# A change to a kernel

A Trainium2 kernel in Tile. Each change is traced through the code before it is run; then its result is given, and at the end why.

## The inputs

From the reference program:

~~~python
D_MODEL = 2048
BATCH = 1
SEQ = 256
DEPTH = 2
N_A_LAYERS = DEPTH // 2
N_B_LAYERS = DEPTH - N_A_LAYERS
SSD_EXPAND = 2
SSD_D_INNER = SSD_EXPAND * D_MODEL
SSD_HEAD_DIM = 64
SSD_N_HEADS = SSD_D_INNER // SSD_HEAD_DIM
SSD_N_GROUPS = 8
SSD_HEADS_PER_GROUP = SSD_N_HEADS // SSD_N_GROUPS
SSD_D_STATE = 128
SSD_CONV_W = 4
SSD_CHUNK = 256
SSD_BC_DIM = SSD_N_GROUPS * SSD_D_STATE
SSD_CONV_DIM = SSD_D_INNER + 2 * SSD_BC_DIM
SSD_IN_DIM = SSD_D_INNER + SSD_CONV_DIM + SSD_N_HEADS
DIL_PATTERNS = ((128, 1), (512, 4), (2048, 16))
DIL_N_GROUPS = len(DIL_PATTERNS)
DIL_HEADS = 8
DIL_HEAD_DIM = 128
DIL_Q_WIDTH = DIL_N_GROUPS * DIL_HEADS * DIL_HEAD_DIM
DIL_OUT_WIDTH = DIL_HEADS * DIL_HEAD_DIM
DIL_IN_DIM = DIL_Q_WIDTH + DIL_OUT_WIDTH
DIL_KV_DIM = 2 * DIL_Q_WIDTH
DIL_BLOCK = 128
DEEPNORM_ALPHA = (2 * DEPTH) ** 0.25
DEEPNORM_BETA = (8 * DEPTH) ** -0.25
LN_EPS = 1e-5
RMS_EPS = 1e-5
kernel_name = "hybrid_yoco_ssd_dilated_alibi_deepnorm"
def setup_inputs(seed: int = 0) -> dict:
    key = jax.random.key(seed)
    ks = jax.random.split(key, 20)
    f32 = jnp.float32
    nA, nB, D = N_A_LAYERS, N_B_LAYERS, D_MODEL
    nrm = lambda k, shp, sc: jax.random.normal(k, shp, f32) * sc
    dt0 = jnp.exp(jax.random.uniform(ks[8], (nA, SSD_N_HEADS), f32,
                                     np.log(1e-3), np.log(1e-1)))
    return {
        "x": nrm(ks[0], (BATCH, SEQ, D), 1.0),
        "c": nrm(ks[1], (BATCH, D), 1.0),
        "ada_w": nrm(ks[2], (DEPTH, D, 3 * D), 0.1 * D ** -0.5),
        "ada_b": nrm(ks[3], (DEPTH, 3 * D), 0.01),
        "ln_g": 1.0 + nrm(ks[4], (DEPTH, D), 0.01),
        "ln_b": nrm(ks[5], (DEPTH, D), 0.01),
        "a_in_w": nrm(ks[6], (nA, D, SSD_IN_DIM), D ** -0.5),
        "a_conv_w": nrm(ks[7], (nA, SSD_CONV_W, SSD_CONV_DIM), SSD_CONV_W ** -0.5),
        "a_conv_b": nrm(ks[9], (nA, SSD_CONV_DIM), 0.01),
        "a_dt_bias": dt0 + jnp.log(-jnp.expm1(-dt0)),
        "a_A_log": jnp.log(jax.random.uniform(ks[10], (nA, SSD_N_HEADS), f32, 1.0, 16.0)),
        "a_D": 1.0 + nrm(ks[11], (nA, SSD_N_HEADS), 0.01),
        "a_norm_g": 1.0 + nrm(ks[12], (nA, SSD_D_INNER), 0.01),
        "a_out_w": nrm(ks[13], (nA, SSD_D_INNER, D), DEEPNORM_BETA * SSD_D_INNER ** -0.5),
        "kv_w": nrm(ks[14], (D, DIL_KV_DIM), D ** -0.5),
        "b_in_w": nrm(ks[15], (nB, D, DIL_IN_DIM), D ** -0.5),
        "b_out_w": nrm(ks[16], (nB, DIL_OUT_WIDTH, D), DEEPNORM_BETA * DIL_OUT_WIDTH ** -0.5),
    }
def setup_inputs(seed=0):
    import zlib
    import numpy as np
    out = dict(_drawn_inputs(seed))
    spreads = {}
    factors = {'ada_b': 6.572, 'ln_g': 4.032, 'ln_b': 3.886, 'a_conv_b': 8.0, 'a_D': 8.0, 'a_norm_g': 8.0}
    for name, (base, spread) in spreads.items():
        noise = np.random.default_rng([zlib.crc32(name.encode()), seed]).standard_normal(out[name].shape)
        drawn = base * np.exp(spread * noise) if base else spread * noise
        out[name] = __import__('jax').numpy.asarray(drawn.astype(out[name].dtype))
    for name, factor in factors.items():
        out[name] = (out[name] * factor).astype(out[name].dtype)
    return out
~~~

## The kernel

This version passes the check below. Lines that stand in the diff are not repeated here, as marked.

~~~python
from contextlib import ExitStack
import numpy as np
import concourse.bass as bass
import concourse.tile as tile
from concourse import mybir
from concourse._compat import with_exitstack
F32 = mybir.dt.float32
F32R = mybir.dt.float32r
I32 = mybir.dt.int32
AF = mybir.ActivationFunctionType
ALU = mybir.AluOpType
AX = mybir.AxisListType
PSUM = bass.MemoryType.PSUM
DRAM = bass.MemoryType.DRAM
P = 128
L = 256
D = 2048
KT = D // P
DI = 4096
G = 8
HPG = 8
NH = 64
H = 8
NG = 3
ALPHA = 4.0 ** 0.25
EPS = 1e-5
# ... lines 27 to 43 stand in the diff
    wp = ctx.enter_context(tc.tile_pool(name="wp", bufs=3))
    act = ctx.enter_context(tc.tile_pool(name="act", bufs=2))
# ... lines 46 to 52 stand in the diff
    nc.sync.dma_start(cc, cst)
    def pv(name):
        a, b = OFF[name]
        return prm[:, a:b]
# ... lines 57 to 68 stand in the diff
        hi = wp.tile([P, 1024], F32R, name="whi")
        S.activation(hi, raw, AF.Copy)
# ... lines 71 to 91 stand in the diff
            for k in range(2):
                kt = 2 * q + k
                for b in range(2):
                    h_, l_ = ahi(kt)[:, b * P:b * P + P], alo(kt)[:, b * P:b * P + P]
# ... lines 96 to 101 stand in the diff
        V.tensor_tensor(dst_lo, val, dst_hi.bitcast(F32), op=ALU.subtract)
    magic = cons.tile([P, 2], I32, name="magic")
    V.memset(magic, 0x5F3759DF)
    def rsqrt(v, tag):
        y = sm.tile([P, 2], F32, name=tag + "y")
        sh = sm.tile([P, 2], I32, name=tag + "s")
        V.tensor_scalar(sh, v.bitcast(I32), 1, None, op0=ALU.logical_shift_right)
        V.tensor_tensor(y.bitcast(I32), magic, sh, op=ALU.subtract)
        t = sm.tile([P, 2], F32, name=tag + "t")
        for _ in range(4):
            V.tensor_tensor(t, y, y, op=ALU.mult)
# ... lines 113 to 161 stand in the diff
        pa = cA.enter_context(tc.tile_pool(name="pa", bufs=1))
        y = [pa.tile([P, 4, L], F32, name=f"y{g}") for g in range(G)]
        dtT = pa.tile([P, 2, NH], F32, name="dtT")
# ... lines 165 to 191 stand in the diff
            V.scalar_tensor_tensor(e, vv, -1.0, vv, op0=ALU.mult, op1=ALU.max)
            S.activation(e, e, AF.Exp, scale=-1.0)
            s_ = pe.tile([64, L], F32, name="s_", bufs=1)
            V.tensor_scalar(s_, e, 2.0, None, op0=ALU.add)
            V.reciprocal(s_, s_)
            V.tensor_tensor(s_, s_, e, op=ALU.mult)
            V.tensor_tensor(e, s_, s_, op=ALU.mult)
            q_ = pe.tile([64, L], F32, name="q_", bufs=1)
            V.tensor_scalar(q_, e, 2.0 / 17, 2.0 / 15, op0=ALU.mult, op1=ALU.add)
            for n in (13, 11, 9, 7, 5, 3, 1):
                V.tensor_tensor(q_, q_, e, op=ALU.mult)
                V.tensor_scalar(q_, q_, 2.0 / n, None, op0=ALU.add)
            V.tensor_tensor(q_, q_, s_, op=ALU.mult)
            dtc = pe.tile([64, L], F32, name="dtc", bufs=1)
            V.scalar_tensor_tensor(dtc, vv, 0.0, q_, op0=ALU.max, op1=ALU.add)
            ea = pe.tile([64, 1], F32, name="ea", bufs=1)
            S.activation(ea, pv("alog")[:64], AF.Exp)
            ac = pe.tile([64, L], F32, name="ac", bufs=1)
            V.tensor_scalar(ac, dtc, ea, -1.0, op0=ALU.mult, op1=ALU.mult)
            aT = pe.tile([P, 2, NH], F32, name="aT", bufs=1)
            for src, dst in ((dtc, dtT), (ac, aT)):
                pt = aux.tile([P, 512], F32, name="aux")[:, :128].rearrange("p (b h) -> p b h", b=2)
                for b in range(2):
                    T.transpose(pt[:, b, :], src[:, b * P:b * P + P], ident[:64, :64])
                V.tensor_copy(dst, pt)
            pc = aux.tile([P, 512], F32, name="aux")[:, :128].rearrange("p (b h) -> p b h", b=2)
            T.matmul(pc[:, 0, :], tri, aT[:, 0, :], start=True, stop=True)
            T.matmul(pc[:, 1, :], ones, aT[:, 0, :], start=True, stop=False)
            T.matmul(pc[:, 1, :], tri, aT[:, 1, :], start=False, stop=True)
            V.tensor_copy(cumT, pc)
            pr = aux.tile([P, 512], F32, name="aux")[:64, :L]
            for b in range(2):
                T.transpose(pr[:, b * P:b * P + P], cumT[:, b, :], ident)
# ... lines 225 to 232 stand in the diff
                S.activation(acc, ps, AF.Identity, bias=pv("convb")[:, ct:ct + 1], scale=w[:, 3:4])
                for j in (2, 1, 0):
                    o = 3 - j
# ... lines 236 to 253 stand in the diff
                T.matmul(pcb[:, 256:384], bm[:, P:L], cm_[:, P:L], start=True, stop=True)
                cb = px.tile([P, 384], F32, name="cb")
                V.tensor_tensor(cb, pcb, cbmask, op=ALU.mult)
                segs = []
                for w in range(2):
                    h0 = g * HPG + 4 * w
                    cbc = px.tile([P, 4, L], F32, name="cbc")
                    nc.sync.dma_start(cbc, bass.AP(tensor=cumd.tensor, offset=cumd.offset + h0 * L,
                                                   ap=[[0, P], [L, 4], [1, L]]))
# ... lines 263 to 302 stand in the diff
                        T.matmul(pss[:, b:b + 1], sq[:, i, b * P:b * P + P], ones[:, 0:1],
# ... lines 304 to 335 stand in the diff
            for b in range(2):
                V.bn_aggr(mv[:, b, :], st[b])
            ve = sm.tile([P, 2], F32, name="ve", bufs=1)
            V.tensor_scalar(ve, mv[:, :, 1], EPS, None, op0=ALU.add)
            r = rsqrt(ve, "l")
            nb = sm.tile([P, 2], F32, name="nb", bufs=1)
            V.scalar_tensor_tensor(nb, mv[:, :, 0], -1.0, r, op0=ALU.mult, op1=ALU.mult)
# ... lines 343 to 414 stand in the diff
                nm = sm.tile([P, 1], F32, name="nm")
                V.tensor_reduce(nm, sc, axis=AX.XY, op=ALU.max, negate=True)
                den = sm.tile([P, 1], F32, name="den")
                S.activation(sc, sc, AF.Exp, bias=nm, accum_out=den)
# ... lines 419 to 425 stand in the diff
                    if g == 1:
# ... lines 427 to 454 stand in the diff
            cs_ = slice(512 * c, 512 * c + 512)
            S.activation(u[b][:, cs_], u[b][:, cs_], AF.Identity, bias=nb[:, b:b + 1], scale=r[:, b:b + 1])
            V.tensor_tensor(u[b][:, cs_], u[b][:, cs_], lnt[:, 0, cs_], op=ALU.mult)
            V.tensor_tensor(u[b][:, cs_], u[b][:, cs_], lnt[:, 1, cs_], op=ALU.add)
            nc.sync.dma_start(out[b * P:b * P + P, cs_], u[b][:, cs_])
def _cm(v):
    return v.reshape(-1, P).T
def _pieces(w, ncol=512, k=2):
    K_, N_ = w.shape
    a = w.reshape(K_ // (P * k), k, P, N_ // ncol, ncol)
    return np.ascontiguousarray(a.transpose(3, 0, 2, 1, 4)).reshape(N_ // ncol, K_ // (P * k), P, k * ncol)
def _dt(w):
    a = np.zeros((2, 8, P, P), w.dtype)
    a[..., :64] = w.reshape(2, 8, P, 64)
    return a.transpose(0, 2, 1, 3).reshape(2, P, 1024)
def _layout(x, c, ada_w, ada_b, ln_g, ln_b, a_in_w, a_conv_w, a_conv_b, a_dt_bias,
            a_A_log, a_D, a_norm_g, a_out_w, kv_w, b_in_w, b_out_w):
    f = np.float32
# ... lines 473 to 480 stand in the diff
    put("dsk", _cm(np.repeat(a_D[0], 64)))
    put("dtb", a_dt_bias[0][:, None])
    put("alog", a_A_log[0][:, None])
    put("lng", _cm(ln_g[0]))
    put("lnb", _cm(ln_b[0]))
    cst = np.zeros((P, NCONST), f)
    i = np.arange(P)
    cst[:, CI:CI + 128] = np.eye(P)
# ... lines 489 to 510 stand in the diff
def kernel(**inputs):
    import concourse.bacc as _bacc
    import concourse.tile as _tile
    from concourse import mybir as _mybir
    from concourse.bass_utils import run_bass_kernel_spmd as _run
    laid = _layout(**{k: np.asarray(v) for k, v in inputs.items()})
    nc = _bacc.Bacc("TRN2", target_bir_lowering=False, num_devices=1)
    arrays, args = {}, {}
    for name, a in laid.items():
        a = np.ascontiguousarray(a)
        arrays[f"in_{name}"] = a
        args[name] = nc.dram_tensor(f"in_{name}", a.shape, _mybir.dt.from_np(a.dtype), kind="ExternalInput").ap()
    out = nc.dram_tensor("out", (L, D), _mybir.dt.float32, kind="ExternalOutput").ap()
    with _tile.TileContext(nc) as tc:
        trunk(tc, out=out, **args)
    r = _run(nc, [arrays], core_ids=[0])
    return np.asarray(r.results[0]["out"]).reshape(1, L, D)
~~~

## The check

Each version is built for the chip and then run in the instruction-level simulator with its race detector on. The run must end, and the outputs must be finite and agree with the reference within bounds. A version can fail by a data race, a semaphore race, a deadlock, NaN or inf, wrong values, a read of memory that it has not written, or a refusal by the build. The simulator fills memory that was never written with NaN and refuses most reads of bytes that still belong to an earlier tile. Tile gives a tile its slot at its first write; tiles of one tag take their slots in the order in which the code first writes them, while other ready work may be reordered; a deadlock over slots is found when the kernel is built.

## Change 1, to the kernel above

~~~diff
--- before.py
+++ after.py
@@ -27,17 +27,17 @@
 SCALE = 128.0 ** -0.5
 NEG = -1.0e30
 SLOPES = [2.0 ** (-8.0 * n / 24.0) for n in range(1, 25)]
-_SIZES = [("c", 16), ("adab", 2 * 2 * 16), ("convw", 48 * 4), ("convb", 48), ("normg", 32),
+_SIZES = [("adab", 2 * 3 * 16), ("convw", 48 * 4), ("convb", 48), ("normg", 32),
           ("dsk", 32), ("dtb", 1), ("alog", 1), ("lng", 16), ("lnb", 16)]
 OFF, _o = {}, 0
 for _n, _s in _SIZES:
     OFF[_n] = (_o, _o + _s)
     _o += _s
 NPAR = _o
-CI, CT, CM, CD, CA = 0, 128, 256, 640, 896
-NCONST = 896 + 768
+CI, CT, CM, NCONST = 0, 128, 256, 640
+CD, CA, NBIAS = 0, 256, 256 + 768
 @with_exitstack
-def trunk(ctx, tc, xT, x, par, cst, gateb_row, lnrow, ada, wdt, win, wout, wkv, wbin, wbout, out):
+def trunk(ctx, tc, xT, x, c, par, cst, bias, lnrow, ada, wdt, win, wout, wkv, wbin, wbout, out):
     nc = tc.nc
     V, S, T, PO = nc.vector, nc.scalar, nc.tensor, nc.gpsimd
     cons = ctx.enter_context(tc.tile_pool(name="cons", bufs=1))
@@ -46,7 +46,13 @@
     sm = ctx.enter_context(tc.tile_pool(name="sm", bufs=2))
     dr = ctx.enter_context(tc.tile_pool(name="dr", bufs=2, space=DRAM))
     mm = ctx.enter_context(tc.tile_pool(name="mm", bufs=4, space=PSUM))
-    aux = ctx.enter_context(tc.tile_pool(name="aux", bufs=4, space=PSUM))
+    aux = ctx.enter_context(tc.tile_pool(name="aux", bufs=2, space=PSUM))
+    def bcast(dst, src, off=0):
+        nc.sync.dma_start(dst, bass.AP(tensor=src.tensor, offset=src.offset + off,
+                                       ap=[[0, P], [1, dst.shape[-1]]]))
+    cb_ = cons.tile([P, D], F32, name="cb_")
+    bcast(cb_, c)
+    S.activation(cb_, cb_, AF.Silu)
     prm = cons.tile([P, NPAR], F32, name="prm")
     nc.sync.dma_start(prm, par)
     cc = cons.tile([P, NCONST], F32, name="cc")
@@ -57,12 +63,10 @@
     ident = cc[:, CI:CI + 128]
     tri = cc[:, CT:CT + 128]
     cbmask = cc[:, CM:CM + 384]
-    dmat = cc[:, CD:CD + 256]
-    amask = cc[:, CA:CA + 768].rearrange("p (g k) -> p g k", g=3)
     ones = cons.tile([P, P], F32, name="ones")
     V.memset(ones, 1.0)
     def load_piece(src):
-        raw = wp.tile([P, 1024], F32, name="raw", bufs=5)
+        raw = wp.tile([P, 1024], F32, name="raw", bufs=6)
         nc.sync.dma_start(raw, src)
         return raw
     def split(raw):
@@ -71,21 +75,38 @@
         lo = wp.tile([P, 1024], F32R, name="wlo")
         V.tensor_tensor(lo, raw, hi.bitcast(F32), op=ALU.subtract)
         return hi.rearrange("p (k n) -> p k n", k=2), lo.rearrange("p (k n) -> p k n", k=2)
-    def cm_quad(src, ahi, alo, nk=KT):
-        ps = [mm.tile([P, 2, L], F32, name="acc") for _ in range(2)]
-        for q in range(nk // 2):
-            hi, lo = split(load_piece(src[q]))
-            for k in range(2):
-                kt = 2 * q + k
-                for n in range(4):
-                    o = ps[n // 2][:, n % 2, :]
-                    c = slice(n * P, n * P + P)
-                    first = kt == 0 and n % 2 == 0
-                    T.matmul(o, hi[:, k, c], ahi[:, kt, :], start=first, stop=False, skip_group_check=True)
-                    T.matmul(o, hi[:, k, c], alo[:, kt, :], start=False, stop=False, skip_group_check=True)
-                    T.matmul(o, lo[:, k, c], ahi[:, kt, :], start=False, stop=kt == nk - 1, skip_group_check=True)
+    jobs = []
+    def background(n, every=1):
+        state[0] += n
+        while state[0] >= every and jobs:
+            state[0] -= every
+            jobs.pop(0)()
+    state = [0]
+    def cm_quads(work, ahi, alo, pre=None, rate=(0, 1)):
+        for q in range(KT // 2):
+            if pre:
+                pre(q)
+            for src, ps in work:
+                hi, lo = split(load_piece(src[q]))
+                for k in range(2):
+                    kt = 2 * q + k
+                    for n in range(4):
+                        o = ps[n // 2][:, n % 2, :]
+                        c_ = slice(n * P, n * P + P)
+                        first = kt == 0 and n % 2 == 0
+                        T.matmul(o, hi[:, k, c_], ahi[:, kt, :], start=first, stop=False, skip_group_check=True)
+                        T.matmul(o, hi[:, k, c_], alo[:, kt, :], start=False, stop=False, skip_group_check=True)
+                        T.matmul(o, lo[:, k, c_], ahi[:, kt, :], start=False, stop=kt == KT - 1, skip_group_check=True)
+                background(*rate)
+    def acc_pair(pool=None):
+        return [(pool or mm).tile([P, 2, L], F32, name="acc") for _ in range(2)]
+    def cm_quad(src, ahi, alo, rate=(0, 1)):
+        ps = acc_pair()
+        cm_quads([(src, ps)], ahi, alo, rate=rate)
+        return ps
+    def tiles(ps):
         return [ps[n // 2][:, n % 2, :] for n in range(4)]
-    def tm_chunk(src, ahi, alo, nk=KT):
+    def tm_chunk(src, ahi, alo, nk=KT, rate=(0, 1)):
         ps = [mm.tile([P, 512], F32, name="acc") for _ in range(2)]
         for q in range(nk // 2):
             hi, lo = split(load_piece(src[q]))
@@ -96,6 +117,7 @@
                     T.matmul(ps[b], h_, hi[:, k, :], start=kt == 0, stop=False)
                     T.matmul(ps[b], h_, lo[:, k, :], start=False, stop=False)
                     T.matmul(ps[b], l_, hi[:, k, :], start=False, stop=kt == nk - 1)
+            background(*rate)
         return ps
     def split_act(dst_hi, dst_lo, val, hi_engine=None):
         S.activation(dst_hi, val, AF.Copy)
@@ -113,49 +135,37 @@
             V.scalar_tensor_tensor(t, t, -0.5, v, op0=ALU.mult, op1=ALU.mult)
             V.scalar_tensor_tensor(y, t, 1.5, y, op0=ALU.add, op1=ALU.mult)
         return y
-    cs = cons.tile([P, KT], F32, name="cs")
-    S.activation(cs, pv("c"), AF.Silu)
-    cpad = cons.tile([P, KT, 32], F32, name="cpad")
-    V.memset(cpad, 0.0)
-    V.tensor_copy(cpad[:, :, 0], cs)
-    sc1 = [cons.tile([P, KT], F32, name=f"sc1_{i}") for i in range(2)]
-    sft = [cons.tile([P, KT], F32, name=f"sft_{i}") for i in range(2)]
+    KIND = ("shift", "scale", "gate")
+    mod = [{k: cons.tile([P, KT], F32, name=f"{k}{i}") for k in KIND} for i in range(2)]
+    gated = [dr.tile([D], F32, name=f"gated{i}", bufs=1) for i in range(2)]
     for i in range(2):
-        a = OFF["adab"][0] + 32 * i
-        V.tensor_copy(sft[i], prm[:, a:a + 16])
-        V.tensor_scalar(sc1[i], prm[:, a + 16:a + 32], 1.0, None, op0=ALU.add)
-    gated = [dr.tile([D], F32, name=f"gated_{i}", bufs=1) for i in range(2)]
-    def ada_block(layer, b):
-        ps = aux.tile([P, 512], F32, name="aux")[:, :256]
-        for kt in range(KT):
-            raw = load_piece(ada[layer, b, kt])
-            for j in range(4):
-                T.matmul(ps[32 * j:32 * j + 32, :], cpad[:, kt, :], raw[:, 256 * j:256 * j + 256],
-                         start=kt == 0, stop=kt == KT - 1)
-        row = sm.tile([P, 256], F32, name="row", bufs=1)
-        V.tensor_copy(row, ps)
-        if b < 4:
-            pt = aux.tile([P, 512], F32, name="aux")[:, :256].rearrange("p (a n) -> p a n", a=2)
-            for a in range(2):
-                T.transpose(pt[:, a, :], row[:, a * P:a * P + P], ident)
-            for dst, j0 in ((sc1[layer], 0), (sft[layer], 64)):
-                d = dst[:, 4 * b:4 * b + 4].rearrange("p (j a) -> p a j", a=2)
-                V.tensor_tensor(d, pt[:, :, j0:j0 + 64:32], d, op=ALU.add)
-        else:
-            for j in range(4):
-                n = (b - 4) * 1024 + 256 * j
-                nc.sync.dma_start(gated[layer][n:n + 256][None, :], row[32 * j:32 * j + 1, :])
-    def bcast(dst, src, off=0):
-        nc.sync.dma_start(dst, bass.AP(tensor=src.tensor, offset=src.offset + off,
-                                       ap=[[0, P], [1, dst.shape[-1]]]))
-    def gate_bcast(layer, t):
-        bcast(t, gated[layer])
-        for n in range(4):
-            gb = sm.tile([P, 512], F32, name="xr")
-            bcast(gb, gateb_row, layer * D + 512 * n)
-            c = slice(512 * n, 512 * n + 512)
-            V.scalar_tensor_tensor(t[:, c], t[:, c], 1.0, gb, op0=ALU.add, op1=ALU.add)
-        return t
+        o = OFF["adab"][0] + 48 * i
+        V.tensor_scalar(prm[:, o + 16:o + 48], prm[:, o + 16:o + 48], 1.0, None, op0=ALU.add)
+    def ada_half(layer, kind, ct, half):
+        raw = load_piece(ada[layer, KIND.index(kind), ct, half])
+        d = mod[layer][kind][:, ct:ct + 1]
+        part = sm.tile([P, 1], F32, name="part", bufs=4)
+        V.scalar_tensor_tensor(raw, raw, 1.0, cb_[:, 1024 * half:1024 * half + 1024], op0=ALU.mult, op1=ALU.mult,
+                               accum_out=part if half else d)
+        if half:
+            o = OFF["adab"][0] + 48 * layer + 16 * KIND.index(kind) + ct
+            V.scalar_tensor_tensor(d, part, prm[:, o:o + 1], d, op0=ALU.add, op1=ALU.add)
+    def gate_out(layer):
+        pt = aux.tile([P, 512], F32, name="aux")[:KT, :P]
+        T.transpose(pt, mod[layer]["gate"], ident)
+        row = sm.tile([KT, P], F32, name="row", bufs=1)
+        V.tensor_copy(row, pt)
+        nc.sync.dma_start(gated[layer].rearrange("(k p) -> k p", p=P), row)
+    def queue(layer, kinds):
+        for ct in range(KT):
+            for kind in kinds:
+                for half in range(2):
+                    jobs.append(lambda kind=kind, ct=ct, half=half: ada_half(layer, kind, ct, half))
+        if "gate" in kinds:
+            jobs.append(lambda: gate_out(layer))
+    def drain():
+        while jobs:
+            jobs.pop(0)()
     hhi = act.tile([P, KT, L], F32R, name="actT")
     hlo = act.tile([P, KT, L], F32R, name="actT")
     with ExitStack() as cA:
@@ -165,27 +175,41 @@
         cumT = pa.tile([P, 2, NH], F32, name="cumT")
         cumd = dr.tile([64, L], F32, name="cumd", bufs=1)
         with ExitStack() as cS:
-            pe = cS.enter_context(tc.tile_pool(name="pe", bufs=2))
-            for b in range(4):
-                ada_block(0, b)
-                xb = pe.tile([P, 4, L], F32, name="xt")
-                nc.sync.dma_start(xb, xT[:, 4 * b:4 * b + 4, :])
-                for k in range(4):
-                    kt = 4 * b + k
-                    t = pe.tile([P, L], F32, name="htmp")
-                    V.tensor_scalar(t, xb[:, k, :], sc1[0][:, kt:kt + 1], sft[0][:, kt:kt + 1],
-                                    op0=ALU.mult, op1=ALU.add)
-                    split_act(hhi[:, kt, :], hlo[:, kt, :], t)
-            pd = mm.tile([P, 512], F32, name="acc")[:, :L]
-            for q in range(2):
-                hi, lo = split(load_piece(wdt[q]))
-                hi, lo = (t.rearrange("p k n -> p (k n)").rearrange("p (k n) -> p k n", n=P) for t in (hi, lo))
-                for k in range(8):
-                    kt = 8 * q + k
-                    T.matmul(pd, hi[:, k, :], hhi[:, kt, :], start=kt == 0, stop=False)
-                    T.matmul(pd, hi[:, k, :], hlo[:, kt, :], start=False, stop=False)
-                    T.matmul(pd, lo[:, k, :], hhi[:, kt, :], start=False, stop=kt == KT - 1)
+            px = cS.enter_context(tc.tile_pool(name="px", bufs=2))
+            first = [acc_pair(), acc_pair()]
+            sz0 = px.tile([P, 4, L], F32, name="sz")
+            pd = aux.tile([P, 512], F32, name="aux")[:, :L]
+            with ExitStack() as c0:
+                pe = c0.enter_context(tc.tile_pool(name="pe", bufs=2))
+                ex = c0.enter_context(tc.tile_pool(name="ex", bufs=2, space=PSUM))
+                first.append(acc_pair(ex))
+                xb = {}
+                def h_tiles(q):
+                    if q % 2 == 0:
+                        xb[0] = pe.tile([P, 4, L], F32, name="xt")
+                        nc.sync.dma_start(xb[0], xT[:, 2 * q:2 * q + 4, :])
+                    for kt in (2 * q, 2 * q + 1):
+                        for kind in ("scale", "shift"):
+                            for half in range(2):
+                                ada_half(0, kind, kt, half)
+                        t = pe.tile([P, L], F32, name="htmp")
+                        V.tensor_scalar(t, xb[0][:, kt % 4, :], mod[0]["scale"][:, kt:kt + 1],
+                                        mod[0]["shift"][:, kt:kt + 1], op0=ALU.mult, op1=ALU.add)
+                        split_act(hhi[:, kt, :], hlo[:, kt, :], t)
+                    if q % 4 == 3:
+                        hi, lo = split(load_piece(wdt[q // 4]))
+                        hi, lo = (t.rearrange("p k n -> p (k n)").rearrange("p (k n) -> p k n", n=P) for t in (hi, lo))
+                        for k in range(8):
+                            kt = 2 * q - 6 + k
+                            T.matmul(pd, hi[:, k, :], hhi[:, kt, :], start=kt == 0, stop=False)
+                            T.matmul(pd, hi[:, k, :], hlo[:, kt, :], start=False, stop=False)
+                            T.matmul(pd, lo[:, k, :], hhi[:, kt, :], start=False, stop=kt == KT - 1)
+                cm_quads(list(zip((win[0], win[4], win[12]), first)), hhi, hlo, pre=h_tiles)
+                for w in range(2):
+                    S.activation(sz0[:, 2 * w:2 * w + 2, :], first[2][w], AF.Silu)
             pd = pd[:64]
+            aux2 = cS.enter_context(tc.tile_pool(name="aux2", bufs=2, space=PSUM))
+            pe = px
             vv = pe.tile([64, L], F32, name="vv", bufs=1)
             V.tensor_scalar(vv, pd, pv("dtb")[:64], None, op0=ALU.add)
             e = pe.tile([64, L], F32, name="e", bufs=1)
@@ -225,8 +249,6 @@
             cumr = pe.tile([64, L], F32, name="cumr", bufs=1)
             V.tensor_copy(cumr, pr)
             nc.sync.dma_start(cumd, cumr)
-        with ExitStack() as cS:
-            px = cS.enter_context(tc.tile_pool(name="px", bufs=2))
             def conv(ps, ct, dst):
                 w = pv("convw")[:, 4 * ct:4 * ct + 4]
                 acc = px.tile([P, L], F32, name="cacc", bufs=3)
@@ -236,18 +258,22 @@
                     V.scalar_tensor_tensor(acc[:, o:], ps[:, :L - o], w[:, j:j + 1], acc[:, o:],
                                            op0=ALU.mult, op1=ALU.add)
                 S.activation(dst, acc, AF.Silu)
-            bc = {}
-            for g in range(G):
-                if g % 2 == 0:
-                    ps = cm_quad(win[g // 2], hhi, hlo)
-                    for i in range(2):
-                        bc[g + i] = px.tile([P, 2, L], F32, name="bcm", bufs=3)
-                        conv(ps[2 * i], 32 + g + i, bc[g + i][:, 0, :])
-                        conv(ps[2 * i + 1], 40 + g + i, bc[g + i][:, 1, :])
-                ps = cm_quad(win[4 + g], hhi, hlo)
-                xs = px.tile([P, 4, L], F32, name="xs")
+            xs, bc, sz = {}, {}, {0: sz0}
+            R = (2, 5)
+            def bc_conv(g, ps):
+                for i in range(2):
+                    bc[g + i] = px.tile([P, 2, L], F32, name="bcm", bufs=3)
+                    conv(tiles(ps)[2 * i], 32 + g + i, bc[g + i][:, 0, :])
+                    conv(tiles(ps)[2 * i + 1], 40 + g + i, bc[g + i][:, 1, :])
+            def xs_conv(g, ps):
+                xs[g] = px.tile([P, 4, L], F32, name="xs")
                 for i in range(4):
-                    conv(ps[i], 4 * g + i, xs[:, i, :])
+                    conv(tiles(ps)[i], 4 * g + i, xs[g][:, i, :])
+            def z_gate(g, ps):
+                sz[g] = px.tile([P, 4, L], F32, name="sz")
+                for w in range(2):
+                    S.activation(sz[g][:, 2 * w:2 * w + 2, :], ps[w], AF.Silu)
+            def stage1(g):
                 pcb = aux.tile([P, 512], F32, name="aux")[:, :384]
                 bm, cm_ = bc[g][:, 0, :], bc[g][:, 1, :]
                 T.matmul(pcb[:, 0:256], bm[:, 0:P], cm_, start=True, stop=True)
@@ -263,40 +289,41 @@
                     seg = px.tile([P, 4, 384], F32, name="seg")
                     for hh in range(4):
                         hd = h0 + hh
-                        V.tensor_scalar(seg[:, hh, 0:256], cbc[:, hh, :], cumT[:, 0, hd:hd + 1], 0.0,
-                                        op0=ALU.subtract, op1=ALU.min)
-                        V.tensor_scalar(seg[:, hh, 256:384], cbc[:, hh, P:L], cumT[:, 1, hd:hd + 1], 0.0,
-                                        op0=ALU.subtract, op1=ALU.min)
-                    S.activation(seg, seg, AF.Exp)
+                        S.activation(seg[:, hh, 0:256], cbc[:, hh, :], AF.Relu, bias=cumT[:, 0, hd:hd + 1], scale=-1.0)
+                        S.activation(seg[:, hh, 256:384], cbc[:, hh, P:L], AF.Relu, bias=cumT[:, 1, hd:hd + 1],
+                                     scale=-1.0)
+                    S.activation(seg, seg, AF.Exp, scale=-1.0)
                     V.tensor_tensor(seg, seg, cb[:, None, :].to_broadcast([P, 4, 384]), op=ALU.mult)
                     segs.append(seg)
                 xd = px.tile([P, 2, 512], F32, name="xd", bufs=1)
                 for b in range(2):
                     px_ = aux.tile([P, 512], F32, name="aux")
                     for i in range(4):
-                        T.transpose(px_[:, i * P:i * P + P], xs[:, i, b * P:b * P + P], ident)
+                        T.transpose(px_[:, i * P:i * P + P], xs[g][:, i, b * P:b * P + P], ident)
                     V.tensor_tensor(xd[:, b, :].rearrange("p (h e) -> p h e", h=HPG),
                                     px_.rearrange("p (h e) -> p h e", h=HPG),
                                     dtT[:, b, g * HPG:(g + 1) * HPG, None].to_broadcast([P, HPG, 64]),
                                     op=ALU.mult)
-                pz = cm_quad(win[12 + g], hhi, hlo)
+                return segs, xd
+            def stage2(g, segs, xd):
                 ys = y[g]
-                sq = px.tile([P, 4, L], F32, name="sq", bufs=1)
                 for i in range(4):
-                    py = aux.tile([P, 512], F32, name="aux")[:, :L]
+                    if i % 2 == 0:
+                        pys = aux2.tile([P, 2, L], F32, name="py")
+                    py = pys[:, i % 2, :]
                     for s in range(2):
                         hh = 2 * i + s
                         o = py[64 * s:64 * s + 64, :]
                         e_ = slice(64 * hh, 64 * hh + 64)
-                        T.matmul(o, xd[:, 0, e_], segs[hh // 4][:, hh % 4, 0:256], start=True, stop=False)
-                        T.matmul(o[:, P:L], xd[:, 1, e_], segs[hh // 4][:, hh % 4, 256:384], start=False, stop=True)
+                        seg = segs[hh // 4][:, hh % 4, :]
+                        T.matmul(o, xd[:, 0, e_], seg[:, 0:256], start=True, stop=False)
+                        T.matmul(o[:, P:L], xd[:, 1, e_], seg[:, 256:384], start=False, stop=True)
                     ct = 4 * g + i
-                    sz = px.tile([P, L], F32, name="sz")
-                    S.activation(sz, pz[i], AF.Silu)
-                    V.scalar_tensor_tensor(ys[:, i, :], xs[:, i, :], pv("dsk")[:, ct:ct + 1], py,
+                    V.scalar_tensor_tensor(ys[:, i, :], xs[g][:, i, :], pv("dsk")[:, ct:ct + 1], py,
                                            op0=ALU.mult, op1=ALU.add)
-                    V.tensor_tensor(ys[:, i, :], ys[:, i, :], sz, op=ALU.mult)
-                    S.activation(sq[:, i, :], ys[:, i, :], AF.Square)
+                V.tensor_tensor(ys, ys, sz[g], op=ALU.mult)
+                sq = px.tile([P, 4, L], F32, name="sq", bufs=1)
+                S.activation(sq, ys, AF.Square)
                 pss = aux.tile([P, 512], F32, name="aux")[:, :2]
                 for b in range(2):
                     for i in range(4):
@@ -304,32 +331,45 @@
                                  start=i == 0, stop=i == 3)
                 ms = sm.tile([P, 2], F32, name="ms")
                 V.tensor_scalar(ms, pss, 1.0 / 512, EPS, op0=ALU.mult, op1=ALU.add)
-                rs = rsqrt(ms, "a")
+                return rsqrt(ms, "a")
+            def stage3(g, rs):
                 prs = aux.tile([P, 512], F32, name="aux")[:, :L]
                 for b in range(2):
                     T.matmul(prs[:, b * P:b * P + P], rs[:, b:b + 1].to_broadcast([P, P]), ident,
                              start=True, stop=True)
                 for i in range(4):
                     ct = 4 * g + i
-                    V.scalar_tensor_tensor(ys[:, i, :], ys[:, i, :], pv("normg")[:, ct:ct + 1], prs,
+                    V.scalar_tensor_tensor(y[g][:, i, :], y[g][:, i, :], pv("normg")[:, ct:ct + 1], prs,
                                            op0=ALU.mult, op1=ALU.mult)
-                if g < 2:
-                    ada_block(0, 4 + g)
-                else:
-                    ada_block(1, g - 2)
+            queue(0, ("gate",))
+            queue(1, ("scale", "shift"))
+            bc_conv(0, first[0])
+            xs_conv(0, first[1])
+            rs = None
+            for g in range(G):
+                if g % 2 == 1 and g < G - 1:
+                    bc_conv(g + 1, cm_quad(win[(g + 1) // 2], hhi, hlo, rate=R))
+                if g < G - 1:
+                    xs_conv(g + 1, cm_quad(win[5 + g], hhi, hlo, rate=R))
+                if rs is not None:
+                    stage3(g - 1, rs)
+                st1 = stage1(g)
+                if g < G - 1:
+                    z_gate(g + 1, cm_quad(win[13 + g], hhi, hlo, rate=R))
+                rs = stage2(g, *st1)
+            stage3(G - 1, rs)
         pn = cA.enter_context(tc.tile_pool(name="pn", bufs=1))
-        gate = gate_bcast(0, pn.tile([P, D], F32, name="gate"))
         yhi = [act.tile([P, KT, L], F32R, name="actT") for _ in range(2)]
         ylo = [pn.tile([P, 4, L], F32R, name=f"ylo{g}") for g in range(G)]
         for g in range(G):
             split_act(yhi[g // 4][:, 4 * (g % 4):4 * (g % 4) + 4, :], ylo[g], y[g])
-        u = [act.tile([P, D], F32, name=f"u{b}", bufs=1) for b in range(2)]
+        pu = ctx.enter_context(tc.tile_pool(name="pu", bufs=1, side="right"))
+        u = [pu.tile([P, D], F32, name=f"u{b}") for b in range(2)]
         st = [sm.tile([P, 4, 6], F32, name=f"st{b}", bufs=1) for b in range(2)]
         def residual(n, ps, b, gate_, xres):
             c = slice(512 * n, 512 * n + 512)
-            t = sm.tile([P, 512], F32, name="rt")
-            V.tensor_tensor(t, ps, gate_[:, c], op=ALU.mult)
-            V.scalar_tensor_tensor(u[b][:, c], xres, ALPHA, t, op0=ALU.mult, op1=ALU.add)
+            V.tensor_tensor(gate_[1], ps, gate_[0], op=ALU.mult)
+            V.scalar_tensor_tensor(u[b][:, c], xres, ALPHA, gate_[1], op0=ALU.mult, op1=ALU.add)
             V.bn_stats(st[b][:, n, :], u[b][:, c])
         def ln_scale():
             mv = sm.tile([P, 2, 2], F32, name="mv", bufs=1)
@@ -343,72 +383,101 @@
             return r, nb
         for n in range(4):
             ps = tm_chunk(wout[n], lambda kt: yhi[kt // 16][:, kt % 16, :], lambda kt: ylo[kt // 4][:, kt % 4, :],
-                          nk=2 * KT)
-            for b in range(2):
-                xr = sm.tile([P, 512], F32, name="xr")
+                          nk=2 * KT, rate=(3, 4))
+            gt = pn.tile([P, 512], F32, name="gt", bufs=2)
+            bcast(gt, gated[0], 512 * n)
+            for b in range(2):
+                xr = pn.tile([P, 512], F32, name="xr", bufs=2)
                 nc.sync.dma_start(xr, x[b * P:b * P + P, 512 * n:512 * n + 512])
-                residual(n, ps[b], b, gate, xr)
+                residual(n, ps[b], b, (gt, pn.tile([P, 512], F32, name="rt", bufs=2)), xr)
+        drain()
         r, nb = ln_scale()
         for c in range(4):
             for b in range(2):
                 cs_ = slice(512 * c, 512 * c + 512)
-                S.activation(u[b][:, cs_], u[b][:, cs_], AF.Identity, bias=nb[:, b:b + 1], scale=r[:, b:b + 1])
+                if b == 0:
+                    S.activation(u[b][:, cs_], u[b][:, cs_], AF.Identity, bias=nb[:, b:b + 1], scale=r[:, b:b + 1])
+                else:
+                    V.tensor_scalar(u[b][:, cs_], u[b][:, cs_], r[:, b:b + 1], nb[:, b:b + 1],
+                                    op0=ALU.mult, op1=ALU.add)
     ph = ctx.enter_context(tc.tile_pool(name="ph", bufs=1))
     xhi, xlo = (act.tile([P, KT, L], F32R, name="actT") for _ in range(2))
     h1hi, h1lo = (ph.tile([P, KT, L], F32R, name=n) for n in ("h1hi", "h1lo"))
-    with ExitStack() as cL:
-        pl = cL.enter_context(tc.tile_pool(name="pl", bufs=3))
-        for kt in range(KT):
+    pb = ctx.enter_context(tc.tile_pool(name="pb", bufs=1))
+    hx, lx = (lambda kt: xhi[:, kt, :]), (lambda kt: xlo[:, kt, :])
+    queue(1, ("gate",))
+    def x_tiles(q):
+        for kt in (2 * q, 2 * q + 1):
             pt = aux.tile([P, 512], F32, name="aux")[:, :L]
             for b in range(2):
                 T.transpose(pt[:, b * P:b * P + P], u[b][:, kt * P:kt * P + P], ident)
             t = pl.tile([P, L], F32, name="xtmp")
             S.activation(t, pt, AF.Identity, bias=pv("lnb")[:, kt:kt + 1], scale=pv("lng")[:, kt:kt + 1])
-            V.tensor_copy(xhi[:, kt, :], t)
-            V.tensor_tensor(xlo[:, kt, :], t, xhi[:, kt, :].bitcast(F32), op=ALU.subtract)
-            t2 = pl.tile([P, L], F32, name="htmp")
-            V.tensor_scalar(t2, t, sc1[1][:, kt:kt + 1], sft[1][:, kt:kt + 1], op0=ALU.mult, op1=ALU.add)
-            S.activation(h1hi[:, kt, :], t2, AF.Copy)
-            V.tensor_tensor(h1lo[:, kt, :], t2, h1hi[:, kt, :].bitcast(F32), op=ALU.subtract)
-        lnr = [pl.tile([P, D], F32, name="lnr", bufs=2) for _ in range(2)]
-        for i in range(2):
-            bcast(lnr[i], lnrow, i * D)
-        for b in range(2):
-            PO.tensor_tensor(u[b], u[b], lnr[0], op=ALU.mult)
-            PO.tensor_tensor(u[b], u[b], lnr[1], op=ALU.add)
-    pb = ctx.enter_context(tc.tile_pool(name="pb", bufs=2))
-    hx, lx = (lambda kt: xhi[:, kt, :]), (lambda kt: xlo[:, kt, :])
+            split_act(xhi[:, kt, :], xlo[:, kt, :], t)
+    kk0 = pb.tile([P, 12, L], F32, name="kk").rearrange("p (g i) l -> p g i l", g=NG)
+    with ExitStack() as cL:
+        pl = cL.enter_context(tc.tile_pool(name="pl", bufs=3))
+        ex = cL.enter_context(tc.tile_pool(name="ex1", bufs=2, space=PSUM))
+        ps = [acc_pair(), acc_pair(), acc_pair(ex)]
+        cm_quads([(wkv[2 * g], ps[g]) for g in range(NG)], xhi, xlo, pre=x_tiles)
+        for g in range(NG):
+            for w in range(2):
+                S.activation(kk0[:, g, 2 * w:2 * w + 2, :], ps[g][w], AF.Copy)
+        for kt in range(KT):
+            t = pl.tile([P, L], F32, name="htmp")
+            S.activation(t, xhi[:, kt, :].bitcast(F32), AF.Identity, bias=mod[1]["shift"][:, kt:kt + 1],
+                         scale=mod[1]["scale"][:, kt:kt + 1])
+            V.scalar_tensor_tensor(t, xlo[:, kt, :].bitcast(F32), mod[1]["scale"][:, kt:kt + 1], t,
+                                   op0=ALU.mult, op1=ALU.add)
+            split_act(h1hi[:, kt, :], h1lo[:, kt, :], t)
+        for n in range(4):
+            cs_ = slice(512 * n, 512 * n + 512)
+            lnr = [pl.tile([P, 512], F32, name=f"lnr{i}", bufs=2) for i in range(2)]
+            for i in range(2):
+                bcast(lnr[i], lnrow, i * D + 512 * n)
+            for b in range(2):
+                PO.tensor_tensor(u[b][:, cs_], u[b][:, cs_], lnr[0], op=ALU.mult)
+                PO.tensor_tensor(u[b][:, cs_], u[b][:, cs_], lnr[1], op=ALU.add)
+    pc2 = ctx.enter_context(tc.tile_pool(name="pc2", bufs=2))
+    aux2 = ctx.enter_context(tc.tile_pool(name="aux3", bufs=2, space=PSUM))
+    bs = pc2.tile([P, NBIAS], F32, name="bs", bufs=1)
+    nc.sync.dma_start(bs, bias)
+    dmat = bs[:, CD:CD + 256]
+    amask = bs[:, CA:CA + 768].rearrange("p (g k) -> p g k", g=3)
     ots = []
+    R = (1, 3)
     for hq in range(2):
-        kk = pb.tile([P, 12, L], F32, name="kk", bufs=1).rearrange("p (g i) l -> p g i l", g=NG)
-        qq = pb.tile([P, 12, L], F32, name="qq", bufs=1).rearrange("p (g i) l -> p g i l", g=NG)
-        vt = pb.tile([P, NG, 2, 512], F32, name="vt", bufs=1)
-        ot = pb.tile([P, 4, L], F32, name="ot")
+        if hq == 0:
+            kk = kk0
+        else:
+            kk = pb.tile([P, 12, L], F32, name="kk").rearrange("p (g i) l -> p g i l", g=NG)
+        qq = pc2.tile([P, 12, L], F32, name="qq", bufs=1).rearrange("p (g i) l -> p g i l", g=NG)
+        vt = pc2.tile([P, NG, 2, 512], F32, name="vt", bufs=1)
+        ot = pc2.tile([P, 4, L], F32, name="ot")
         ots.append(ot)
+        if hq == 1:
+            for g in range(NG):
+                ps = cm_quad(wkv[2 * g + hq], xhi, xlo, rate=R)
+                for w in range(2):
+                    S.activation(kk[:, g, 2 * w:2 * w + 2, :], ps[w], AF.Copy)
         for g in range(NG):
-            ps = cm_quad(wkv[2 * g + hq], xhi, xlo)
-            for i in range(4):
-                S.activation(kk[:, g, i, :], ps[i], AF.Copy)
-            ps = cm_quad(wbin[2 * g + hq], h1hi, h1lo)
-            for i in range(4):
-                S.activation(qq[:, g, i, :], ps[i], AF.Copy)
+            ps = tm_chunk(wkv[6 + 2 * g + hq], hx, lx, rate=R)
+            for b in range(2):
+                S.activation(vt[:, g, b, :], ps[b], AF.Copy)
         for g in range(NG):
-            ps = tm_chunk(wkv[6 + 2 * g + hq], hx, lx)
-            for b in range(2):
-                S.activation(vt[:, g, b, :], ps[b], AF.Copy)
-        if hq == 0:
-            ada_block(1, 4)
-            ada_block(1, 5)
+            ps = cm_quad(wbin[2 * g + hq], h1hi, h1lo, rate=R)
+            for w in range(2):
+                S.activation(qq[:, g, 2 * w:2 * w + 2, :], ps[w], AF.Copy)
         for i in range(4):
             h = 4 * hq + i
-            pT = pb.tile([P, NG, 384], F32, name="pT", bufs=2)
+            pT = pc2.tile([P, NG, 384], F32, name="pT", bufs=1)
             for b in range(2):
                 n = P * (b + 1)
-                sc = pb.tile([P, NG, n], F32, name=f"sc{b}", bufs=1)
+                sc = pc2.tile([P, NG, n], F32, name=f"sc{b}", bufs=1)
                 for g in range(NG):
                     pq = aux.tile([P, 512], F32, name="aux")[:, :n]
                     T.matmul(pq, qq[:, g, i, b * P:b * P + P], kk[:, g, i, :n], start=True, stop=True)
-                    bi = pb.tile([P, 256], F32, name="bi", bufs=2)[:, :n]
+                    bi = pc2.tile([P, 256], F32, name="bi", bufs=2)[:, :n]
                     V.scalar_tensor_tensor(bi, dmat[:, 256 - n:], SLOPES[g * H + h], amask[:, g, 256 - n:],
                                            op0=ALU.mult, op1=ALU.add)
                     V.scalar_tensor_tensor(sc[:, g, :], pq, SCALE, bi, op0=ALU.mult, op1=ALU.add)
@@ -419,7 +488,7 @@
                 V.reciprocal(den, den)
                 V.tensor_scalar(sc, sc, den, None, op0=ALU.mult)
                 for g in range(NG):
-                    pp = aux.tile([P, 512], F32, name="aux")[:, :n]
+                    pp = aux2.tile([P, 512], F32, name="po")[:, :n]
                     for kb in range(b + 1):
                         T.transpose(pp[:, kb * P:kb * P + P], sc[:, g, kb * P:kb * P + P], ident)
                     d = pT[:, g, 0:P] if b == 0 else pT[:, g, P:384]
@@ -427,28 +496,31 @@
                         V.tensor_copy(d, pp)
                     else:
                         S.activation(d, pp, AF.Copy)
-            po = aux.tile([P, 512], F32, name="aux")[:, :L]
+            po = aux2.tile([P, 512], F32, name="po")[:, :L]
             for g in range(NG):
                 T.matmul(po, vt[:, g, 0, i * P:i * P + P], pT[:, g, 0:256], start=g == 0, stop=False)
                 T.matmul(po[:, P:L], vt[:, g, 1, i * P:i * P + P], pT[:, g, 256:384], start=False, stop=g == NG - 1)
             V.tensor_copy(ot[:, i, :], po)
-        pz = cm_quad(wbin[6 + hq], h1hi, h1lo)
-        for i in range(4):
-            sz = pb.tile([P, L], F32, name="sz")
-            S.activation(sz, pz[i], AF.Silu)
-            V.tensor_tensor(ot[:, i, :], ot[:, i, :], sz, op=ALU.mult)
-    oghi, oglo = (pb.tile([P, 12, L], F32R, name=n, bufs=1) for n in ("kk", "qq"))
+        pz = cm_quad(wbin[6 + hq], h1hi, h1lo, rate=R)
+        sz = pc2.tile([P, 4, L], F32, name="sz", bufs=1)
+        for w in range(2):
+            S.activation(sz[:, 2 * w:2 * w + 2, :], pz[w], AF.Silu)
+        V.tensor_tensor(ot, ot, sz, op=ALU.mult)
+    drain()
+    oghi = pb.tile([P, 12, L], F32R, name="kk")
+    oglo = pc2.tile([P, 12, L], F32R, name="qq", bufs=1)
     for hq in range(2):
         c = slice(4 * hq, 4 * hq + 4)
         split_act(oghi[:, c, :], oglo[:, c, :], ots[hq])
-    gate1 = gate_bcast(1, act.tile([P, D], F32, name="actT"))
+    gt = act.tile([P, 2, D], F32, name="actT")
+    bcast(gt[:, 0, :], gated[1])
     lnt = act.tile([P, 2, D], F32, name="actT")
     for i in range(2):
         bcast(lnt[:, i, :], lnrow, (2 + i) * D)
     for n in range(4):
         ps = tm_chunk(wbout[n], lambda kt: oghi[:, kt, :], lambda kt: oglo[:, kt, :], nk=H)
         for b in range(2):
-            residual(n, ps[b], b, gate1, u[b][:, 512 * n:512 * n + 512])
+            residual(n, ps[b], b, (gt[:, 0, 512 * n:512 * n + 512], gt[:, 1, 512 * (n % 4):512 * (n % 4) + 512]), u[b][:, 512 * n:512 * n + 512])
     r, nb = ln_scale()
     for c in range(4):
         for b in range(2):
@@ -473,8 +545,8 @@
     par = np.zeros((P, NPAR), f)
     def put(name, a):
         par[:a.shape[0], OFF[name][0]:OFF[name][1]] = a
-    put("c", _cm(c[0]))
-    put("adab", np.concatenate([_cm(ada_b[i, j * D:(j + 1) * D]) for i in range(2) for j in range(2)], 1))
+    ab = ada_b.reshape(2, 3, KT, P)
+    put("adab", ab.transpose(3, 0, 1, 2).reshape(P, 96))
     put("convw", a_conv_w[0].T.reshape(48, P, 4).transpose(1, 0, 2).reshape(P, 192))
     put("convb", _cm(a_conv_b[0]))
     put("normg", _cm(a_norm_g[0]))
@@ -489,22 +561,20 @@
     up = (i[:, None] <= i[None, :]).astype(f)
     cst[:, CT:CT + 128] = up
     cst[:, CM:CM + 384] = np.concatenate([up, np.ones((P, P), f), up], 1)
+    bias = np.zeros((P, NBIAS), f)
     delta = 128 + i[:, None] - np.arange(256)[None, :]
-    cst[:, CD:CD + 256] = -delta
+    bias[:, CD:CD + 256] = -delta
     for g, (win_, dil) in enumerate(((128, 1), (512, 4), (2048, 16))):
         ok = (delta >= 0) & (delta % dil == 0) & (delta <= win_)
-        cst[:, CA + 256 * g:CA + 256 * g + 256] = np.where(ok, 0.0, NEG)
-    a = ada_w.reshape(2, KT, P, 3, 4, 512)
-    ss = a[:, :, :, [1, 0]].transpose(0, 4, 1, 2, 3, 5).reshape(2, 4, KT, P, 1024)
-    gg = a[:, :, :, 2].reshape(2, KT, P, 2, 1024).transpose(0, 3, 1, 2, 4)
-    ada = np.concatenate([ss, gg], 1)
+        bias[:, CA + 256 * g:CA + 256 * g + 256] = np.where(ok, 0.0, NEG)
+    ada = ada_w.reshape(2, 2, 1024, 3, KT, P).transpose(0, 3, 4, 1, 5, 2)
     w = a_in_w[0]
     z, xs, bb, cc, dt = (w[:, a:b] for a, b in ((0, 4096), (4096, 8192), (8192, 9216), (9216, 10240), (10240, 10304)))
     bc = np.stack([bb.reshape(D, G, P), cc.reshape(D, G, P)], 2).reshape(D, 2048)
     win = _pieces(np.concatenate([bc, xs, z], 1))
     return {
-        "xT": x[0].T.reshape(KT, P, L).transpose(1, 0, 2), "x": x[0], "par": par, "cst": cst,
-        "gateb_row": ada_b[:, 2 * D:], "lnrow": np.stack([ln_g[0], ln_b[0], ln_g[1], ln_b[1]]),
+        "xT": x[0].T.reshape(KT, P, L).transpose(1, 0, 2), "x": x[0], "c": c, "par": par, "cst": cst, "bias": bias,
+        "lnrow": np.stack([ln_g[0], ln_b[0], ln_g[1], ln_b[1]]),
         "ada": ada, "wdt": _dt(dt), "win": win,
         "wout": _pieces(a_out_w[0]), "wkv": _pieces(kv_w), "wbin": _pieces(b_in_w[0]), "wbout": _pieces(b_out_w[0]),
     }
~~~

### Trace

1. Hunks in diff order:
   - Constants: `par` loses `c`, and `adab` becomes 96 wide. `dmat` and `amask` move to a `bias` input.
   - Pools: `aux` goes from 4 to 2 banks, `raw` from 5 to 6 slots, and `cb_` is new.
   - `cm_quads`, `acc_pair` and a `jobs` list with `background` are new.
   - `ada_block` (TensorE) becomes `ada_half` (VectorE with `accum_out`) plus `gate_out`.
   - Phase A interleaves three quads with `h_tiles`, using PSUM pools `ex` and `aux2`.
   - The group loop splits into `stage1/2/3`. `seg` uses Relu then Exp, and `py` holds pairs.
   - `u` moves to `pu` (side right). Gates arrive in 512-column pieces.
   - - Phase B gains `x_tiles`, `kk0`, `ex1`, `pc2`, `aux3`.
   - The host layout follows these.

2. Parameters. The sizes 96+192+48+32+32+1+1+16+16 give NPAR=434. `ab.transpose(3, 0, 1, 2)` puts column 48·layer+16·kind+ct in place, which is the index `ada_half` forms. The old code took shift first, then scale, and gate from `2 * D` on; `KIND` has that order. The +1.0 covers o+16:o+48, scale and gate, replacing the two old additions of 1. `cst` ends at 256+384=640 and `bias` at 1024. All input argument names in `trunk` are keys of the returned dict.

3. `ada_half`. The host array is (layer, half, 1024, kind, ct, p), transposed to (layer, kind, ct, half, p, 1024), so `ada[layer, kind, ct, half]` is [128,1024] with output channel on partitions. It is multiplied by `cb_[:, 1024*half:...]`, silu of c broadcast to every partition. Half 0 sums into `d`, half 1 into `part`, then `d = part + bias + d`. Both are written before they are read. Operands are fp32 SBUF with free size 1024 on both sides. That `accum_out` holds the plain row sum is taken from the name and from the softmax use `accum_out=den` on a fresh tile. For this VectorE form the Trainium skill says only that an accumulator output exists, so a small doubt stays.

4. PSUM banks. Phase A start: mm 4 + aux 2 + ex 2 = 8. `ex` closes with `c0` before `aux2` opens, so 8 again. Phase B: mm 4 + aux 2 + ex1 2, then aux3 2 after `cL` closes. Each `[P, 2, L]` fp32 tile is 2048 bytes, one bank.

5. Accumulation bits in `cm_quads`. n=0 at kt=0 has start and clears the bank; n=1 starts with start=False on clear bits and overwrites. n=2 and 3 do the same in the second tile. Three interleaved pairs use six different banks. The Trainium skill's PSUM page allows `first_mm` only on the first matmul of a bank with disjoint columns, which is this case.
   In `stage2`, `py` i=1 starts in the bank that holds i=0. By then i=0 has finished its matmuls, and the clear touches bits, not data. The two halves s=0,1 are in different quadrants. Does PE writing i=1 collide with VectorE reading i=0? Both are in one tile, and Tile serializes same-bank pairs of two engines.

6. `h_tiles`. q=0 loads xT 0:4 and makes kt 0,1; q=1 makes kt 2,3 by `kt % 4`; q=2 loads 4:8; q=7 makes 14,15. At q=3 kt=2·3-6+k=0..7, and at q=7 it is 8..15, all already in `hhi`. `pre(q)` runs before the matmuls on 2q, 2q+1. `pd` is first written at q=3 and takes one aux slot; nothing else takes aux until `vv` has read it, except the free second slot.

7. Slots across the group loop. mm: `first[0]` and `first[1]` fill four slots, and `bc_conv(0)`, `xs_conv(0)` read them before win[5] asks for a slot.
   bcm, 3 slots: bc0→0, bc1→1; at g=1 bc2→2, bc3→0 after `stage1(0)`. At g=3 bc4→1 (bc1 used at g=1), bc5→2 (bc2 used at g=2), while bc3 in slot 0 is still to be read. At g=5 bc6→0, bc7→1, after `stage1(3)` and `stage1(4)`. No cycle.
   xs and sz, 2 slots: g+1 takes that of g-1, last read in `stage2(g-1)`. seg: two per group, both read in `stage2(g)` before the next `stage1`. xd is alike. Last trip g=7 issues no quad, and the indices reach win[3], win[11], win[19], the ends of the three sections.

8. Decay. Relu(cum−cbc) then Exp of its negative equals exp(min(cbc−cum,0)), as before, and cannot overflow. `stage3(g-1, rs)` runs before `rs` is replaced; the final `stage3` closes g=7. `y[g]` is complete before `split_act`.

9. Jobs. Queue: 33 for gate 0, then 64. Phase A has 17 quads × 8 = 136 calls × 2 = 272, over 5 = 54 jobs. So `gate_out(0)`, job 33, precedes `bcast(gt, gated[0], ...)`. `wout` gives 64 calls × 3 = 192 units over 4, enough for the other 43; `drain()` covers the rest before `mod[1]` is read.
   Does the unspent `state[0]`, about 20, matter? The next `background(0, 1)` pops about that many gate-1 jobs at once. They write only raw, `part` and gate columns; only their timing changes. `gated[1]` is complete at the second `drain()`, before its broadcast. `gate_out` takes one aux slot, and no aux tile is held across a `background` call.

10. Phase B values. xhi·scale+shift plus xlo·scale gives h. `u` is changed by GpSimd after the transposes in program order, SBUF only. actT's two slots go hhi/hlo, yhi, xhi/xlo, gt/lnt, each after the last reader. `kk` hq=1 follows the last score matmul on `kk0`; `oghi` and `oglo` follow likewise. Half 1 of `gt` is written by `residual` before it is read. The second residual's index 512·(n%4) stays within 2048.

11. Space in bytes, attention phase:
   - cons 8192+1760+2560+512+32+384 = 13440.
   - wp 24576+12288+12288 = 49152; act 32768.
   - sm 384+128+512+64+192+32+64+128 = 1504.
   - pu 16384, ph 32768, pb 12288.
   - pc2: bs 4096, qq 12288, vt 12288, ot 8192, pT 4608, sc 1536+3072, bi 2048, sz 4096 = 52224.
   
   Sum 210528, against about 208 KiB: about 2300 left. Phase A start: 13440+49152+32768+1504+pa 33792 = 130656. Add px (57344 for the group loop, 7712 for the dt part) 65056 and pe 10240: 205952. The out-projection, with pn 45056 and pu 16384, is 192096. All fit, the first narrowly.

12. Remaining legality. `gate_out` transposes [128,16] to [16,128] in PSUM, copied by VectorE and stored as (k p), matching channel ct·128+p. The matmul outputs stay within one bank.

13. Weighing. No certain fault was met. The riskiest new access is `accum_out=part if half else d`, whose sum is closed by `V.scalar_tensor_tensor(d, part, prm[:, o:o + 1], d, ...)`. After it come the about 2300 bytes of slack in the attention phase. The forecast is a pass, with a space refusal or wrong values as the alternatives.

Verdict before the run: it passes the check (chance of passing: 84 in 100).

### Result

The version passed the check.

## Why change 1 passed

A near version produced NaN or inf:

~~~text
NonfiniteError: dt.float32@cbc_1667_set+512:[[1024, 128], [1, 256]]_acted has 47 nonfinite elements, 0.1434326171875%
~~~

From that version to this one:

~~~diff
--- before.py
+++ after.py
@@ -174,5 +174,4 @@
         dtT = pa.tile([P, 2, NH], F32, name="dtT")
         cumT = pa.tile([P, 2, NH], F32, name="cumT")
-        ncumT = pa.tile([P, 2, NH], F32, name="ncumT")
         cumd = dr.tile([64, L], F32, name="cumd", bufs=1)
         with ExitStack() as cS:
@@ -245,5 +244,4 @@
             T.matmul(pc[:, 1, :], tri, aT[:, 1, :], start=False, stop=True)
             V.tensor_copy(cumT, pc)
-            V.tensor_scalar(ncumT, pc, -1.0, None, op0=ALU.mult)
             pr = aux.tile([P, 512], F32, name="aux")[:64, :L]
             for b in range(2):
@@ -292,8 +290,9 @@
                     for hh in range(4):
                         hd = h0 + hh
-                        S.activation(seg[:, hh, 0:256], cbc[:, hh, :], AF.Exp, bias=ncumT[:, 0, hd:hd + 1])
-                        S.activation(seg[:, hh, 256:384], cbc[:, hh, P:L], AF.Exp, bias=ncumT[:, 1, hd:hd + 1])
-                    V.scalar_tensor_tensor(seg, seg, 1.0, cb[:, None, :].to_broadcast([P, 4, 384]),
-                                           op0=ALU.min, op1=ALU.mult)
+                        S.activation(seg[:, hh, 0:256], cbc[:, hh, :], AF.Relu, bias=cumT[:, 0, hd:hd + 1], scale=-1.0)
+                        S.activation(seg[:, hh, 256:384], cbc[:, hh, P:L], AF.Relu, bias=cumT[:, 1, hd:hd + 1],
+                                     scale=-1.0)
+                    S.activation(seg, seg, AF.Exp, scale=-1.0)
+                    V.tensor_tensor(seg, seg, cb[:, None, :].to_broadcast([P, 4, 384]), op=ALU.mult)
                     segs.append(seg)
                 xd = px.tile([P, 2, 512], F32, name="xd", bufs=1)
~~~

`cum` falls along the sequence, since `ac` is `dtc` times `ea` times -1.0. For positions that `cbmask` will zero, `cbc` minus `cumT` is therefore positive and can be large.

The passing code applies the limit before the exponential. `AF.Relu` with `bias=cumT[...]` and `scale=-1.0` gives max(cum − cbc, 0), and `S.activation(seg, seg, AF.Exp, scale=-1.0)` then sees only arguments at or below zero. Its results lie between 0 and 1, equal to exp(min(cbc − cum, 0)) up to rounding.

The near version ran `AF.Exp` on the raw difference, with `bias=ncumT[...]`, and only afterwards applied `op0=ALU.min` with 1.0. The message names an activated view of `cbc`, [128, 256], with 47 nonfinite elements; 47 of 32768 is the printed 0.1434%. The view fits the first `AF.Exp` line, and `+512`, if it counts elements, is `hh` 2. The likely value is inf from overflow.

The deciding rule comes from the message: an activation's result must be finite too, even where it is only an intermediate. By the code, min(inf, 1.0) would be 1.0 and the masked product 0, so the near output might still have been right. No chip run shows that.

The trace in hindsight. The forecast was right. Step 8 decided it: "Relu(cum−cbc) then Exp of its negative" bounds the exponential before it runs, and it states that this "cannot overflow". It is the place the near version broke, although the closing step ranked `accum_out` and the space slack above it.

The recounts agree: 434 parameter columns, 17 quads and 272 units giving 54 jobs, 43 left against 192 units, 210528 bytes and about 2300 free.

Two clauses above are false, without effect on the verdict. Step 9 says that no aux tile is held across a `background` call, but `pd` is held from q=3 to q=7 while `cm_quads` calls `background`; `jobs` is empty then, so nothing takes a slot. Step 1 says that gates arrive in 512-column pieces, which holds only for layer 0: `bcast(gt[:, 0, :], gated[1])` loads the whole row.

The pass settles in the simulator step 3's doubt about `accum_out`, which rested on its name and the softmax use, and at the build the narrow fit of step 11. The chip's behaviour is not run.

To carry over. When a masked decay exponential is rewritten, check that the clamp to zero stands before `AF.Exp`; a later min can mend the value, but the checker still refuses the nonfinite intermediate.
